# A change to a kernel

A Trainium2 kernel in Tile. Each change is traced through the code before it is run; then its result is given, and at the end why.

## The inputs

From the reference program:

~~~python
D_MODEL = 1024
BATCH = 1
SEQ = 512
DEPTH = 1
CHUNK = 64
EPS = 1e-6
A_HEADS = 8
A_DK = 128
A_DV = 256
CONV_W = 4
B_HEADS = 4
B_DK = 256
B_DV = 512
ROPE_BASE = 10000.0
D_FF = 4 * D_MODEL
A_QK = A_HEADS * A_DK
A_V = A_HEADS * A_DV
B_QK = B_HEADS * B_DK
B_V = B_HEADS * B_DV
IN_SIZES = (A_QK, A_QK, A_V, A_V, A_HEADS, A_HEADS, B_QK, B_QK, B_V, B_V, D_MODEL, D_MODEL)
D_IN = sum(IN_SIZES)
GRID_W = 64
HEAD_DIM = 64
NA_HEADS = 8
NA_KH_MAX = 8
NA_KW = 16
NA_QBLK = 16
NA_BAND = 2 * NA_KW
NA_W = NA_HEADS * HEAD_DIM
GQA_HEADS = 8
GQA_KV_HEADS = 2
GQA_QBLK = 128
ROPE_THETA = 10000.0
GQA_Q_W = GQA_HEADS * HEAD_DIM
GQA_KV_W = GQA_KV_HEADS * HEAD_DIM
MEM_TOKENS = 256
MEM_HEADS = 4
MEM_HEAD_DIM = 128
MEM_W = MEM_HEADS * MEM_HEAD_DIM
N_BRANCH = 3
BRANCH_WIDTH = 512
GATE_W = N_BRANCH * D_MODEL
IN_W = 3 * NA_W + GQA_Q_W + 2 * GQA_KV_W + MEM_W + GATE_W
N_EXPERTS = 16
EC_CAPACITY_FACTOR = 2
D_FF_EXPERT = 1024
LN_EPS = 1e-5
RMS_EPS = 1e-6
NEG_INF = -1e30
def setup_inputs(seed=0):
    out = dict(first_inputs(seed))
    for name, value in second_inputs(seed + 1).items():
        if name != "x":
            out[name + "_2"] = value
    return out
def setup_inputs(seed=0):
    import zlib
    import numpy as np
    out = dict(_drawn_inputs(seed))
    spreads = {}
    factors = {'b_gate_2': 8.0,
     'na_rpb_2': 8.0,
     'gqa_q_gain_2': 8.0,
     'gqa_k_gain_2': 8.0,
     'ln2_b_2': 2.75}
    for name, (base, spread) in spreads.items():
        noise = np.random.default_rng([zlib.crc32(name.encode()), seed]).standard_normal(out[name].shape)
        drawn = base * np.exp(spread * noise) if base else spread * noise
        out[name] = __import__('jax').numpy.asarray(drawn.astype(out[name].dtype))
    for name, factor in factors.items():
        out[name] = (out[name] * factor).astype(out[name].dtype)
    return out
~~~

## The kernel

This version passes the check below. Parts that the changes do not touch are left out, as marked.

~~~python
import math
from contextlib import ExitStack
from itertools import chain, islice as take
import numpy as np
import concourse.bass as bass
import concourse.tile as tile
from concourse import bacc, bass_utils, mybir
F32 = mybir.dt.float32
F32R = mybir.dt.float32r
I32 = mybir.dt.int32
U32 = mybir.dt.uint32
AF = mybir.ActivationFunctionType
OP = mybir.AluOpType
AX = mybir.AxisListType
PSUM = bass.MemoryType.PSUM
P = 128
D = 1024
T = 512
EPS = 1e-6
LN_EPS = 1e-5
ALPHA = 2.0 ** 0.25
NE = 16
CAP = 64
def units_t(w):
    k, n = w.shape
    return np.ascontiguousarray(
        w.reshape(k // 1024, 8, P, n // P, P).transpose(3, 0, 2, 1, 4)
    ).reshape(n // P, k // 1024, P, 1024)
def units_o(w, kb=2):
    k, n = w.shape
    c = 1024 // kb
    return np.ascontiguousarray(
        w.reshape(k // (kb * P), kb, P, n // c, c).transpose(3, 0, 2, 1, 4)
    ).reshape(n // c, k // (kb * P), P, 1024)
def cols(v):
    return np.ascontiguousarray(np.asarray(v).reshape(-1, P).T)
# ... lines 37 to 137 left out
class Builder:
    def __init__(self, tc, d, out, dump=None):
        self.tc, self.nc, self.d, self.out = tc, tc.nc, d, out
        self.dump = dump or (lambda name, ap: None)
    def load(self, pool, name, shape, src=None, eng=None, dtype=F32, tag=None, bufs=None):
        t = pool.tile(shape, dtype, name=name, tag=tag or name, bufs=bufs)
        src = self.d[name] if src is None else src
        dst = t if len(shape) == len(src.shape) else t.rearrange(
            {3: "p a b -> p (a b)", 4: "p a b c -> p (a b c)"}[len(shape)])
        (eng or self.nc.scalar).dma_start(dst, src)
        return t
    def unit(self, src, pool=None, bufs=None):
        nc = self.nc
        if pool is not None:
            raw = self.wp.tile([P, 1024], F32, name="raw", tag="raw", bufs=self.RAW)
            nc.sync.dma_start(raw, src)
            hi = pool.tile([P, 1024], F32R, name="rhi", tag="rhi", bufs=bufs)
            lo = pool.tile([P, 1024], F32R, name="rlo", tag="rlo", bufs=bufs)
# ... lines 156 to 158 left out
        raw = self.wp.tile([P, n], F32, name="raw", tag="raw", bufs=self.RAW)
        nc.sync.dma_start(raw, src)
        hi = self.wp.tile([P, n], F32R, name="whi", tag="whi", bufs=self.SPL)
        nc.scalar.copy(hi, raw)
        lo = self.wp.tile([P, n], F32R, name="wlo", tag="wlo", bufs=self.SPL)
# ... lines 164 to 166 left out
    def mm3(self, ps, a, b, start, stop):
        mm = self.nc.tensor.matmul
        mm(ps, a[0], b[0], start=start, stop=False)
        mm(ps, a[0], b[1], start=False, stop=False)
        mm(ps, a[1], b[0], start=False, stop=stop)
    @staticmethod
    def blk(x, k):
        return tuple(t[k] if isinstance(t, list) else t[:, k] for t in x)
    def proj_t(self, srcs, x, n=T):
        ps = self.pp.tile([P, T], F32, name="mm", tag="mm")[:, :n]
        for g, src in enumerate(srcs):
            hi, lo = self.unit(src)
            for k in range(8):
                s = slice(k * P, k * P + P)
                self.mm3(ps, (hi[:, s], lo[:, s]), self.blk(x, g * 8 + k), g == 0 and k == 0,
                         g == len(srcs) - 1 and k == 7)
        return ps
    @staticmethod
    def tok(x, k, tb):
        return tuple(t[tb][:, k] if isinstance(t, list) else t[:, k, tb * P:tb * P + P] for t in x)
    def proj_o(self, srcs, x, k0=0, kb=2, nt=4, last=True):
        n = 1024 // kb
        ps = [self.pp.tile([P, T], F32, name="mm", tag="mm")[:, :n] for _ in range(nt)]
        for g, src in enumerate(srcs):
            hi, lo = self.unit(src)
            for tb in range(nt):
                for k in range(kb):
                    s = slice(k * n, k * n + n)
                    kk = k0 + g * kb + k
                    self.mm3(ps[tb], self.tok(x, kk, tb), (hi[:, s], lo[:, s]),
                             g == 0 and k == 0, g == len(srcs) - 1 and k == kb - 1)
        return ps
    def rsqrt(self, src, n):
        nc = self.nc
        v = nc.vector
        i0 = self.sm.tile([P, n], I32, name="rsi", tag="rsi")
        y = self.sm.tile([P, n], F32, name="rsy", tag="rsy")
        a = self.sm.tile([P, n], F32, name="rsa", tag="rsa")
        v.tensor_scalar(i0, src.bitcast(I32), 1, None, op0=OP.logical_shift_right)
        v.tensor_scalar(y.bitcast(I32), i0, -1.0, float(0x5F3759DF), op0=OP.mult, op1=OP.add)
        if n == 1:
            half = self.sm.tile([P, 1], F32, name="rsh", tag="rsh")
# ... lines 209 to 217 left out
    def split(self, hi, lo, full):
        self.nc.scalar.copy(hi, full)
        self.nc.vector.tensor_tensor(lo, full, hi.bitcast(F32), OP.subtract)
    def rows_rstd(self, x, n, eps, mean):
        nc = self.nc
        ss = self.sm.tile([P, 4], F32, name="ss", tag="ss")
        for tb in range(4):
            j = self.wk.tile([P, 1024], F32, name="junk", tag="junk", bufs=1)
            nc.scalar.activation(j[:, :n], x[:, tb], AF.Square, accum_out=ss[:, tb:tb + 1])
        nc.vector.tensor_scalar(ss, ss, 1.0 / mean, eps, op0=OP.mult, op1=OP.add)
        return self.rsqrt(ss, 4)
    def layer1(self):
# ... lines 230 to 232 left out
        with tc.tile_pool(name="l1c", bufs=1, reuse_waits="tile") as cp:
            xn = cp.tile([P, 8, T], F32R, name="xnhi"), cp.tile([P, 8, T], F32R, name="xnlo")
            with tc.tile_pool(name="xin", bufs=1, side="right", reuse_waits="tile") as xp:
# ... lines 236 to 239 left out
                self.wbh = [cp.tile([P, 8, 16], F32R, name="wb" + c) for c in "hl"]
                for tb in (0, 2):
                    ss = self.sm.tile([P, 2], F32, name="ssx", tag="ssx")
                    for j in range(2):
                        t = self.wk.tile([P, 1024], F32, name="junk", tag="junk", bufs=1)
# ... lines 245 to 253 left out
            oa_d = self.dp.tile([P, 16, T], F32, name="oa_d")
            gate_d = self.dp.tile([P, 16, T], F32, name="gate_d")
            zb_d = self.dp.tile([P, 16, T], F32, name="zb_d")
            ob_d = self.dp.tile([P, 16, T], F32, name="ob_d")
            ya_d = self.dp.tile([P, 8, T], F32, name="ya_d")
            side = self.side_units(xn, gate_d, zb_d)
            self.rv = {h: cp.tile([P, 4, T], F32, name="rv", tag="rv", bufs=2) for h in range(2)}
            with tc.tile_pool(name="oan", bufs=1, reuse_waits="tile") as op:
# ... lines 262 to 264 left out
            bp = brb.enter_context(tc.tile_pool(name="brb", bufs=1, side="right", reuse_waits="tile"))
            near = self.near(bp, 4)
            self.retention(xn, ncols, ob_d, near, zb_d, side, cp)
            ob = self.spooled(brb.enter_context(
                tc.tile_pool(name="brb2", bufs=1, side="right", reuse_waits="tile")), ob_d, 12, near)
# ... lines 270 to 275 left out
        def late(name):
            return self.late.enter_context(
                tc.tile_pool(name=name, bufs=1, side="right", reuse_waits="tile"))
        with tc.tile_pool(name="l1m", bufs=1, reuse_waits="tile") as cp:
            mg = cp.tile([P, 8, T], F32R, name="mghi"), cp.tile([P, 8, T], F32R, name="mglo")
            def merge_in(i, ps):
                def get(src, tag):
                    t = self.wk.tile([P, T], F32, name=tag, tag=tag, bufs=2)
                    nc.gpsimd.dma_start(t, src)
                    return t
                ga, gb, ya = get(gate_d[:, i], "cy"), get(gate_d[:, 8 + i], "ct"), get(ya_d[:, i], "sd")
                v.scalar_tensor_tensor(ya, ga, 1.0, ya, op0=OP.add, op1=OP.mult)
                v.scalar_tensor_tensor(gb, gb, 1.0, ps, op0=OP.add, op1=OP.mult)
                v.tensor_tensor(ya, ya, gb, OP.add)
                act.activation(mg[0][:, i], ya, AF.Copy, scale=0.5)
                v.scalar_tensor_tensor(mg[1][:, i], ya, 0.5, mg[0][:, i].bitcast(F32),
                                       op0=OP.mult, op1=OP.subtract)
# ... lines 293 to 297 left out
            x1 = cp.tile([P, 4, D], F32, name="x1")
            self.x2_d = self.dp.tile([T, D], F32, name="x2_d")
            self.mk = lp.tile([P, 4, 256], F32, name="mk")
            self.mv = lp.tile([P, 2, T], F32, name="mv")
# ... lines 302 to 304 left out
            self.x2t = lp.tile([P, 8, T], F32R, name="x2hi"), lp.tile([P, 8, T], F32R, name="x2lo")
            self.mlp(x1, mg)
    def branch_a(self, xn, oa_d, near, ya_d, side):
        w = self.d["w_bra"]
        with self.tc.tile_pool(name="bra", bufs=1, reuse_waits="tile") as bp:
            oa = self.spooled(bp, oa_d, 14, near)
            for _ in side:
                pass
            for i in range(8):
                self.to_dram(ya_d[:, i], self.proj_t([w[i, 0], w[i, 1]], oa))
    def to_dram(self, dst, ps):
        t = self.wk.tile([P, T], F32, name="sd", tag="sd", bufs=2)
        self.nc.scalar.copy(t, ps)
        self.nc.gpsimd.dma_start(dst, t)
    def spooled(self, pool, src, n, near=((), ())):
        nc = self.nc
        out = [], []
        tiles = [[pool.tile([P, min(2, n - i), T], F32R, name="sp%s%d" % (c, i)) for c in "hl"]
                 for i in range(0, n, 2)]
        for i, (hi, lo) in enumerate(tiles):
            m = hi.shape[1]
            t = pool.tile([P, 2, T], F32, name="spraw", tag="spraw", bufs=3)[:, :m]
# ... lines 327 to 332 left out
    def near(self, pool, n):
        return [[pool.tile([P, T], F32R, name="near%s%d" % (c, i)) for i in range(n)] for c in "hl"]
    def put_block(self, dst, i, near, t):
        n = i - (dst.shape[1] - len(near[0]))
        if n < 0:
            self.nc.gpsimd.dma_start(dst[:, i], t)
        else:
            self.split(near[0][n], near[1][n], t)
    def mem_in(self, mem):
        for i in range(2):
            t = self.wp.tile([P, 4, 256], F32, name="raw", tag="raw", bufs=self.RAW)
            self.nc.sync.dma_start(t, self.d["memt"][:, i * 1024:i * 1024 + 1024].rearrange("p (a b) -> p a b", a=4))
            self.split(mem[0][:, 4 * i:4 * i + 4], mem[1][:, 4 * i:4 * i + 4], t)
    def row(self, pool, i, eng=None):
        t = pool.tile([P, D], F32, name="row%d" % i, tag="row%d" % i)
        (eng or self.nc.scalar).dma_start(t, self.d["n_rows"][i:i + 1, :].to_broadcast([P, D]))
        return t
    def sumsq(self, acc, parts):
        nc = self.nc
        s = self.sm.tile([P, len(parts)], F32, name="sq_p", tag="sq_p")
        for i, p in enumerate(parts):
            j = self.wk.tile([P, 1024], F32, name="junk", tag="junk", bufs=1)
            nc.scalar.activation(j[:, :p.shape[1]], p, AF.Square, accum_out=s[:, i:i + 1])
        if len(parts) == 2:
            nc.vector.tensor_tensor(acc, s[:, 0:1], s[:, 1:2], OP.add)
            return acc
        return s
    def rstd(self, parts, n, eps):
        nc = self.nc
        s = self.sm.tile([P, 1], F32, name="rst", tag="rst")
        s = self.sumsq(s, parts)
        nc.vector.tensor_scalar(s, s, 1.0 / n, eps, op0=OP.mult, op1=OP.add)
        return self.rsqrt(s, 1)
    def rows_to_cols(self, x, tb, dst):
        nc = self.nc
        ts = slice(tb * P, tb * P + P)
        for b in range(0, 8, 4):
            ps = self.pp.tile([P, T], F32, name="tp", tag="g").rearrange("p (b c) -> p b c", b=4)
            for j in range(4):
                nc.tensor.transpose(ps[:, j], x[:, (b + j) * P:(b + j) * P + P], self.ident)
            nc.scalar.copy(dst[0][:, b:b + 4, ts], ps)
            nc.vector.tensor_tensor(dst[1][:, b:b + 4, ts], ps, dst[0][:, b:b + 4, ts].bitcast(F32),
                                    OP.subtract)
    def resident(self, srcs, pool, bufs):
        return [self.unit(s, pool, bufs) for s in srcs]
    def out_tb(self, units, x, tb, n=512):
        ps = self.pp.tile([P, T], F32, name="mm", tag="mm")
        m = 2 * len(units)
        for kk in range(m):
            hi, lo = units[kk // 2]
            s = slice(kk % 2 * 512, kk % 2 * 512 + 512)
            self.mm3(ps, self.tok(x, kk, tb), (hi[:, s], lo[:, s]), kk == 0, kk == m - 1)
        return ps
    def mix1(self, mg, x1):
        nc, d = self.nc, self.d
        v = nc.vector
        with self.tc.tile_pool(name="mix", bufs=1, reuse_waits="tile") as mp:
            w = [self.resident([d["w_o"][c, g] for g in range(4)], mp, 8) for c in range(2)]
            post, pre = self.row(mp, 0), self.row(mp, 6)
            mem = mp.tile([P, 8, 256], F32R, name="memhi"), mp.tile([P, 8, 256], F32R, name="memlo")
# ... lines 393 to 395 left out
            for tb in range(4):
                ps = [self.out_tb(w[c], mg, tb) for c in range(2)]
                r = self.rstd(ps, float(D), EPS)
                for c in range(2):
                    s = slice(c * T, c * T + T)
                    t = self.wk.tile([P, T], F32, name="sd", tag="sd", bufs=2)
# ... lines 402 to 404 left out
                t = mp.tile([P, D], F32, name="hrow", tag="hrow", bufs=1)
# ... lines 406 to 411 left out
    def mlp(self, x1, hn):
        tc, nc, d = self.tc, self.nc, self.d
        v, act = nc.vector, nc.scalar
        with tc.tile_pool(name="mlp", bufs=1, reuse_waits="tile") as mp:
            ah, al = self.x2t
            acc = mp.tile([P, 4, D], F32, name="acc")
            post = self.row(mp, 1)
            for f in range(4):
                for i in range(8):
                    ps = self.proj_t([d["w_up"][f * 8 + i, 0]], hn)
                    t = self.wk.tile([P, T], F32, name="cy", tag="cy", bufs=2)
# ... lines 423 to 451 left out
    def retention(self, xn, ncols, ob_d, near, zb_d, side, cp):
        tc, nc, d = self.tc, self.nc, self.d
        with tc.tile_pool(name="ret", bufs=1, reuse_waits="tile") as rp:
            rope = self.load(rp, "rope", [P, 2, T])
            nbh = rp.tile([P, 16], F32, name="nbh")
# ... lines 457 to 460 left out
            for h in range(4):
                nxt = {}
                fill = [self.ret_proj(h + 1, xn, nxt, rp, rope)] if h < 3 else []
                if h in (1, 2):
                    self.rv[h + 1] = cp.tile([P, 4, T], F32, name="rv", tag="rv", bufs=2)
# ... lines 466 to 469 left out
    def ret_proj(self, h, xn, cur, rp, rope):
# ... lines 471 to 473 left out
        for n, base in (("q", 0), ("k", 8)):
            o = [[rp.tile([P, T], F32R, name="r%s%d%s" % (n, i, c)) for c in "hl"] for i in range(2)]
# ... lines 476 to 479 left out
            for i, (c1, c2, op) in enumerate(((cos, sin, OP.subtract), (sin, cos, OP.add))):
                t = [rp.tile([P, T], F32, name="rt", tag="rt", bufs=4) for _ in range(2)]
# ... lines 482 to 486 left out
    def ret_v(self, h, xn):
        ps = self.proj_o([self.d["w_vb"][h, g] for g in range(4)], xn)
        for tb in range(4):
            self.nc.scalar.copy(self.rv[h][:, tb], ps[tb])
        yield
    def ret_head(self, h, cur, ob_d, near, zb_d, rp, nbh):
# ... lines 493 to 496 left out
        for b in range(4):
            z = rp.tile([P, T], F32, name="rz", tag="rz", bufs=4)
            nc.gpsimd.dma_start(z, zb_d[:, 4 * h + b])
            zs.append(z)
        dec = rp.tile([P, T], F32, name="dec", tag="dec", bufs=2)
        nc.scalar.dma_start(dec, self.d["ret"][:, h * T:h * T + T])
        vs = [rp.tile([P, 4, T], F32R, name="rv" + c) for c in "hl"]
# ... lines 504 to 506 left out
        for i in range(4):
            n = T - i * P
            ps = pp.tile([P, T], F32, name="rs", tag="g")
# ... lines 510 to 512 left out
            t = rp.tile([P, T], F32, name="rt", tag="rt", bufs=4)
            v.tensor_tensor(t[:, :n], ps[:, :n], dec[:, :n], OP.mult)
            pt.append([rp.tile([P, T], F32R, name="pt%d%s" % (i, c)) for c in "hl"])
            self.split(pt[i][0][:, :n], pt[i][1][:, :n], t[:, :n])
        yield
        o = rp.tile([P, 4, T], F32, name="ro", tag="ro", bufs=1)
        for j in range(4):
            ps = pp.tile([P, T], F32, name="rp", tag="g")
# ... lines 521 to 529 left out
        for b in range(4):
            ps = pp.tile([P, T], F32, name="rt_p", tag="g")
            for j in range(4):
                pe.transpose(ps[:, j * P:j * P + P], o[:, j, b * P:b * P + P], self.ident)
            t = self.wk.tile([P, T], F32, name="sd", tag="sd", bufs=2)
# ... lines 535 to 537 left out
    def side_units(self, xn, gate_d, zb_d):
        nc, d = self.nc, self.d
        for i in range(32):
            ps = self.proj_t([(d["w_gb"] if i < 16 else d["w_gate"])[i % 16, 0]], xn)
            t = self.wk.tile([P, T], F32, name="sd", tag="sd", bufs=2)
            nc.scalar.activation(t, ps, AF.Tanh, scale=0.5)
            if i < 16:
                nc.vector.scalar_tensor_tensor(t, t, 1.0, ps, op0=OP.add, op1=OP.mult)
            nc.gpsimd.dma_start((zb_d if i < 16 else gate_d)[:, i % 16], t)
            yield
    def gdn(self, xn, ncols, oa_d, near, side):
        tc, nc, d, pp = self.tc, self.nc, self.d, self.pp
        v, act, pe = nc.vector, nc.scalar, nc.tensor
        NT = 4
        with tc.tile_pool(name="gdn", bufs=1, reuse_waits="tile") as gp:
            adt = gp.tile([P, 16], F32, name="adt")
# ... lines 554 to 560 left out
            nah = gp.tile([P, 2], F32, name="nah")
            v.tensor_scalar(nah, ncols[:, 0:2], 0.5, None, op0=OP.mult)
            ones = gp.tile([P, P], F32, name="ones")
            v.memset(ones, 1.0)
            zero = gp.tile([P, T], F32, name="sq", tag="sq")
            v.memset(zero, 0.0)
            l_d = [self.dp.tile([NT, P * P + P], F32, name="l_d%d" % i) for i in range(2)]
            t_d = [self.dp.tile([NT, P * P + P], F32, name="t_d%d" % i) for i in range(2)]
            for t in t_d:
                nc.gpsimd.dma_start(self.whole(t), zero.rearrange("p (t c) -> p t c", t=NT))
            g_d = self.dp.tile([8, T], F32, name="g_d")
            wbh = self.wbh
            bps = pp.tile([P, T], F32, name="bd", tag="mm")[:16]
            for k in range(8):
                self.mm3(bps, (wbh[0][:, k], wbh[1][:, k]), (xn[0][:, k], xn[1][:, k]), k == 0, k == 7)
            bds = gp.tile([16, T], F32, name="bds")
            act.copy(bds, bps)
            bd = pp.tile([P, T], F32, name="bdt", tag="g")
# ... lines 579 to 581 left out
            def sm(name):
                return gp.tile([P, 8, NT], F32, name=name)
# ... lines 584 to 587 left out
            ea = gp.tile([P, 8], F32, name="ea")
# ... lines 589 to 601 left out
            gps = pp.tile([P, T], F32, name="gps", tag="g")
            pe.matmul(gps[:, 0:32], cum, gf, start=True, stop=True)
            pe.matmul(gps[:, 32:64], ones, gf, start=True, stop=True)
            gt = pp.tile([P, T], F32, name="gt", tag="g")[:8]
            for tb in range(NT):
                pe.matmul(gt[:, tb * P:tb * P + P], g[:, :, tb], cum, start=True, stop=True)
            gts = gp.tile([8, T], F32, name="gts")
# ... lines 609 to 635 left out
    def merge(main, fill, every):
        n = 0
        for _ in main:
            n += 1
            if n % every == 0:
                next(fill, None)
        for _ in fill:
            pass
    def gdn_proj(self, h, xn, cur, gp, cw):
        d = self.d
        cur["kq"] = kq = gp.tile([P, 2, T], F32, name="kq", tag="kq", bufs=2)
        cur["v"] = vv = gp.tile([P, 2, T], F32, name="v", tag="v", bufs=2)
        cur["zs"] = []
        for u, dst in ((8 + h, kq[:, 0]), (h, kq[:, 1]), (16 + 2 * h, vv[:, 0]), (17 + 2 * h, vv[:, 1])):
            self.conv_silu(self.proj_t([d["w_qkvz"][u, 0]], xn), cw[:, u], dst)
            yield
    def gdn_z(self, h, xn, cur, gp):
        nc, d = self.nc, self.d
        for e in range(2):
            zp = self.proj_t([d["w_qkvz"][32 + 2 * h + e, 0]], xn)
            zt = self.wk.tile([P, T], F32, name="ct", tag="ct", bufs=2)
            nc.scalar.activation(zt, zp, AF.Tanh, scale=0.5)
            zs = gp.tile([P, T], F32, name="zs", tag="zs", bufs=2)
            nc.vector.scalar_tensor_tensor(zs, zt, 1.0, zp, op0=OP.add, op1=OP.mult)
            cur["zs"].append(zs)
            yield
    def conv_silu(self, ps, cwb, out, bufs=2):
        v, act = self.nc.vector, self.nc.scalar
        y = self.wk.tile([P, T], F32, name="cy", tag="cy", bufs=bufs)
        t = self.wk.tile([P, T], F32, name="ct", tag="ct", bufs=bufs)
        act.activation(y, ps, AF.Copy, scale=cwb[:, 3:4])
        for s in (1, 2, 3):
            v.scalar_tensor_tensor(y[:, s:], ps[:, :T - s], cwb[:, 3 - s:4 - s], y[:, s:],
                                   op0=OP.mult, op1=OP.add)
        act.activation(t, y, AF.Tanh)
        v.scalar_tensor_tensor(out, t, 1.0, y, op0=OP.add, op1=OP.mult)
    @staticmethod
    def whole(t):
        return bass.AP(tensor=t.tensor, offset=t.offset, ap=[[P, P], [P * P + P, 4], [1, P]])
    def gdn_head(self, h, cur, oa_d, near, gp, cw, nah, dmask, lev, eye, ones, beta, gc, egc, egl, ld,
# ... lines 676 to 678 left out
        NT = 4
        dk = 128
        ident = self.ident
        def tl(name, shape, bufs=1):
            return gp.tile(shape, F32, name=name, tag=name, bufs=bufs)
        def ps4(name):
            return pp.tile([P, T], F32, name=name, tag="g").rearrange("p (t c) -> p t c", t=NT)
        def bc(col, n):
            return col.unsqueeze(2).to_broadcast([P, NT, n])
        kq, vv = cur["kq"], cur["v"]
        k, q = kq[:, 0], kq[:, 1]
        gb = tl("gb", [P, NT, P], 2)
# ... lines 691 to 694 left out
        ss = self.sm.tile([P, 8], F32, name="ss8", tag="ss8")
        for tb in range(NT):
            j = self.wk.tile([P, 1024], F32, name="junk", tag="junk", bufs=1)
# ... lines 698 to 700 left out
        st = pp.tile([P, T], F32, name="st", tag="g")
# ... lines 702 to 723 left out
        for tb in range(NT):
            if tb % 2 == 0:
                kk = pp.tile([P, T], F32, name="kk", tag="g").rearrange("p (t a c) -> p t a c", t=2, a=2)
# ... lines 727 to 733 left out
        def diag(t):
            return bass.AP(tensor=t.tensor, offset=t.offset, ap=[[16 * P + 16, 32], [P, 16], [1, 16]])
# ... lines 736 to 792 left out
        for tb in range(NT):
            if tb % 2 == 0:
                ups = pp.tile([P, T], F32, name="ups", tag="g")
# ... lines 796 to 808 left out
        S = None
        for tb in range(NT):
            po = pp.tile([P, T], F32, name="po", tag="g")
# ... lines 812 to 817 left out
            if tb < 3:
                ps2 = pp.tile([P, T], F32, name="ps2", tag="g")[:, :256]
# ... lines 820 to 829 left out
            S = S2
            yield
        ss = self.sm.tile([P, 4], F32, name="ss", tag="ss")
        for tb in range(NT):
            j = self.wk.tile([P, 1024], F32, name="junk", tag="junk", bufs=1)
# ... lines 835 to 843 left out
        for e in range(2):
# ... lines 845 to 847 left out
            oa = self.wk.tile([P, T], F32, name="sd", tag="sd", bufs=2)
# ... lines 849 to 852 left out
    def layer2(self):
        tc, nc, d = self.tc, self.nc, self.d
        v = nc.vector
        with tc.tile_pool(name="l2", bufs=1, reuse_waits="tile") as cp:
            y_d = self.dp.tile([P, 12, T], F32, name="y_d")
            gate_d = self.dp.tile([P, 24, T], F32, name="gate2_d")
# ... lines 859 to 864 left out
            with tc.tile_pool(name="yt", bufs=1, reuse_waits="tile") as bp:
# ... lines 866 to 870 left out
                self.acc = self.right("acc").tile([P, 4, D], F32, name="acc")
                self.x3_d = self.dp.tile([T, D], F32, name="x3_d")
                for tb in range(4):
                    nc.gpsimd.dma_start(self.acc[:, tb], self.x2_d[tb * P:tb * P + P])
                mp = self.late.enter_context(
                    tc.tile_pool(name="mg2", bufs=1, side="right", reuse_waits="tile"))
                mg = tuple(zip(*[[mp.tile([P, 8, P], F32R, name="mg%s%d" % (c, tb)) for c in "hl"]
# ... lines 878 to 883 left out
    def right(self, name):
        return self.keep.enter_context(self.tc.tile_pool(name=name, bufs=1, side="right", reuse_waits="tile"))
    def attention(self, yt, gates):
# ... lines 887 to 889 left out
        with tc.tile_pool(name="att", bufs=1, reuse_waits="tile") as ap:
            self.ap = ap
            cur = {}
            with tc.tile_pool(name="na", bufs=1, reuse_waits="tile") as self.np:
# ... lines 894 to 897 left out
            with tc.tile_pool(name="gqa", bufs=1, reuse_waits="tile") as self.np:
# ... lines 899 to 901 left out
    def na_proj(self, x, cur):
        nc, d, ap = self.nc, self.d, self.ap
        q = cur["nq"] = self.np.tile([P, 4, T], F32, name="nq")
        k = cur["nk"] = self.np.tile([P, 4, T], F32, name="nk")
        vb = cur["nv"] = self.np.tile([P, 8, T], F32, name="nv")
        vd = self.dp.tile([T, T], F32, name="vna_d")
        ps = self.proj_o([d["v_v"][0, g] for g in range(4)], x)
        for tb in range(4):
            t = self.wk.tile([P, T], F32, name="sd", tag="sd", bufs=2)
# ... lines 911 to 925 left out
    def softmax_tail(self, p, sums, n):
        nc = self.nc
        r = self.sm.tile([P, n], F32, name="smr%d" % n, tag="smr%d" % n)
        nc.vector.reciprocal(r, sums)
        for i in range(n):
            nc.vector.tensor_scalar(p[:, i], p[:, i], r[:, i:i + 1], None, op0=OP.mult)
    def out_rows(self, y_d, blk, ps, view=None):
        nc = self.nc
        o = t = self.wk.tile([P, T], F32, name="sd", tag="sd", bufs=2)
        if view:
            o, ps = view(t), ps.rearrange("p (c r q) -> p c r q", r=8, c=4)
        nc.scalar.copy(o, ps)
        self.put_block(y_d, blk, self.ynear, t)
    def na_heads(self, j, cur, yt):
# ... lines 940 to 943 left out
        pv = pp.tile([P, T], F32, name="npv", tag="g")
        for o in range(2):
            h = 2 * j + o
            rows = slice(o * 64, o * 64 + 64)
            bias = self.np.tile([P, 3, 256], F32, name="nb", tag="nb", bufs=2)
            nc.gpsimd.dma_start(bias.rearrange("p a b -> p (a b)"), self.d["nabias"][h])
            p = ap.tile([P, 4, 256], F32, name="np", tag="np", bufs=2)
            mx = self.sm.tile([P, 4], F32, name="nmx", tag="nmx")
            sums = self.sm.tile([P, 4], F32, name="nsum", tag="nsum")
            for cb in range(4):
                if cb % 2 == 0:
                    ps = pp.tile([P, T], F32, name="ns", tag="g").rearrange("p (a c) -> p a c", a=2)
# ... lines 956 to 968 left out
            pt = self.np.tile([P, 2, T], F32, name="npt", tag="npt", bufs=2)
            for hf in range(2):
                tp = pp.tile([P, T], F32, name="ntp", tag="g")
# ... lines 972 to 981 left out
    def gqa_proj(self, x, cur):
        nc, d, ap, np_ = self.nc, self.d, self.ap, self.np
        v, act, pe = nc.vector, nc.scalar, nc.tensor
        raw = np_.tile([P, 4, 10, 64], F32, name="gqk")
        vg = cur["gv"] = ap.tile([P, 4, 2, 64], F32, name="gv")
        qt = cur["gq"] = ap.tile([P, 8, T], F32R, name="gq")
        kt = cur["gk"] = ap.tile([P, 4, T], F32R, name="gk")
        gain = np_.tile([P, 10, 64], F32, name="gains")
# ... lines 990 to 1001 left out
        ms = np_.tile([P, 40], F32, name="gms")
        for tb in range(4):
            j = self.wk.tile([P, 1024], F32, name="junk", tag="junk", bufs=1)[:, :640]
# ... lines 1005 to 1010 left out
        for tb in range(4):
# ... lines 1012 to 1018 left out
            m = [np_.tile([P, 10, 32], F32, name="gm", tag="gm", bufs=4) for _ in range(4)]
# ... lines 1020 to 1025 left out
            parts = np_.tile([P, 12, 2, 64], F32R, name="gparts", tag="gparts")
# ... lines 1027 to 1034 left out
            for i in range(3):
                tp = self.pp.tile([P, T], F32, name="gqp", tag="g")
# ... lines 1037 to 1041 left out
    def gqa_heads(self, j, cur, yt):
        nc, pp, ap = self.nc, self.pp, self.ap
        v, act, pe = nc.vector, nc.scalar, nc.tensor
        pts = [self.np.tile([P, 4, T], F32, name="gpt", tag="gpt", bufs=4) for _ in range(2)]
        for qb in range(4):
            qs = slice(qb * P, qb * P + P)
            for o in range(2):
                ps = pp.tile([P, T], F32, name="gs", tag="g")
                for i in range(2):
                    pe.matmul(ps, cur["gq"][:, 2 * j + o, qs], cur["gk"][:, 2 * o + i], start=i == 0, stop=i == 1)
                nm = self.sm.tile([P, 1], F32, name="gnm", tag="gnm")
                sums = self.sm.tile([P, 1], F32, name="gsum", tag="gsum")
                v.tensor_reduce(nm, ps, AX.X, OP.max, negate=True)
                p = self.np.tile([P, 1, T], F32, name="gp", tag="gp", bufs=3)
                act.activation(p[:, 0], ps, AF.Exp, bias=nm, accum_out=sums)
                self.softmax_tail(p, sums, 1)
                tp = pp.tile([P, T], F32, name="gtp", tag="g")
# ... lines 1059 to 1062 left out
        pv = pp.tile([P, T], F32, name="gpv", tag="g")
# ... lines 1064 to 1069 left out
    def qm_proj(self, x, cur):
        q = cur["mq"] = self.np.tile([P, 4, T], F32, name="mq")
        for j in range(4):
            self.nc.scalar.activation(q[:, j], self.proj_t([self.d["v_qm"][j, 0]], x), AF.Copy,
                                      scale=128.0 ** -0.5)
            yield
    def mem_head(self, j, cur, yt):
        nc, pp, ap = self.nc, self.pp, self.ap
        v, act, pe = nc.vector, nc.scalar, nc.tensor
        p = ap.tile([P, 4, 256], F32, name="np", tag="np", bufs=2)
        nm = self.sm.tile([P, 4], F32, name="nmx", tag="nmx")
        sums = self.sm.tile([P, 4], F32, name="nsum", tag="nsum")
        for hf in range(2):
            ps = pp.tile([P, T], F32, name="ms", tag="g").rearrange("p (a c) -> p a c", a=2)
# ... lines 1084 to 1094 left out
        pv = pp.tile([P, T], F32, name="mpv", tag="g")
        for m in range(2):
            tp = pp.tile([P, T], F32, name="mtp", tag="g")
            for qb in range(4):
                pe.transpose(tp[:, qb * P:qb * P + P], p[:, qb, m * P:m * P + P], self.ident)
            pt = self.np.tile([P, T], F32, name="mpt", tag="mpt", bufs=2)
# ... lines 1101 to 1104 left out
    def gates2(self, x, gate_d, bg):
        nc, d = self.nc, self.d
        for i in [br * 8 + b for b in range(8) for br in range(3)]:
            ps = self.proj_t([d["v_gate"][i, 0]], x)
            t = self.wk.tile([P, T], F32, name="sd", tag="sd", bufs=2)
            nc.scalar.activation(t, ps, AF.Tanh, bias=bg[:, i:i + 1], scale=0.5)
            nc.gpsimd.dma_start(gate_d[:, i], t)
            yield
    def merge2(self, yt, gate_d, mg):
        tc, nc, d = self.tc, self.nc, self.d
        v, act = nc.vector, nc.scalar
        for pr in range(4):
            un = [self.unit(d["v_br"][pr, i]) for i in range(3)]
            for o in range(2):
                b = 2 * pr + o
                s = None
                for br in range(3):
                    ps = self.pp.tile([P, T], F32, name="mm", tag="mm")
# ... lines 1123 to 1128 left out
                    t = self.wk.tile([P, T], F32, name="g2", tag=("cy", "ct", "sd")[br], bufs=2)
# ... lines 1130 to 1139 left out
    def mean_rstd(self, st):
        v = self.nc.vector
        n = st.shape[1]
        ag = self.sm.tile([P, n, 2], F32, name="bag", tag="bag")
        for i in range(n):
            v.bn_aggr(ag[:, i], st[:, i].rearrange("p a b -> p (a b)"))
        ve = self.sm.tile([P, n], F32, name="bve", tag="bve")
        v.tensor_scalar(ve, ag[:, :, 1], LN_EPS, None, op0=OP.add)
        return ag[:, :, 0], self.rsqrt(ve, n)
    def mix2(self, mg):
        tc, nc, d = self.tc, self.nc, self.d
        v, act, pe = nc.vector, nc.scalar, nc.tensor
        self.afft = self.rt.tile([48, 256], F32, name="afft")
        v.memset(self.afft, 0.0)
        with tc.tile_pool(name="mix2", bufs=1, reuse_waits="tile") as mp:
# ... lines 1155 to 1158 left out
            st = mp.tile([P, 4, 2, 6], F32, name="st")
            lf = mp.tile([P, 4, 16], F32, name="lf")
# ... lines 1161 to 1164 left out
            lg = [self.pp.tile([P, T], F32, name="lg", tag="g") for _ in range(2)]
            lg = [lg[tb // 3][:, tb * 16:tb * 16 + 16] for tb in range(4)]
            norm = {}
            def logits(tb, h):
                tp = self.pp.tile([P, T], F32, name="tp", tag="g")
                for i in range(4):
                    c0 = h * T + i * P
                    pe.transpose(tp[:, i * P:i * P + P], self.acc[:, tb, c0:c0 + P], self.ident)
                xt = mp.tile([P, 4, P], F32, name="x3t", tag="x3t", bufs=3)
                act.copy(xt, tp.rearrange("p (a b) -> p a b", a=4))
                for i in range(4):
                    k = 4 * h + i
                    pe.matmul(lg[tb], xt[:, i], wg[:, k], start=k == 0, stop=k == 7)
            def add(tb, ps):
                x = self.acc[:, tb, T:]
                v.scalar_tensor_tensor(x, x, ALPHA, ps, op0=OP.mult, op1=OP.add)
                v.bn_stats(st[:, tb, 1], x)
                mu, r = self.mean_rstd(st[:, tb:tb + 1])
                nb = self.sm.tile([P, 1], F32, name="nb", tag="lnb")
                v.scalar_tensor_tensor(nb, mu, -1.0, r, op0=OP.mult, op1=OP.mult)
                norm[tb] = r, nb
            def fix(tb):
                r, nb = norm[tb]
                t = self.sm.tile([P, 16], F32, name="lt", tag="lt")
                v.scalar_tensor_tensor(t, cg, nb, cb, op0=OP.mult, op1=OP.add)
                v.scalar_tensor_tensor(lf[:, tb], lg[tb], r, t, op0=OP.mult, op1=OP.add)
            def rows(tb):
                x, (r, nb) = self.acc[:, tb], norm[tb]
                for h in range(2):
                    hs = slice(h * T, h * T + T)
                    act.activation(x[:, hs], x[:, hs], AF.Identity, bias=nb, scale=r)
                    (v if tb < 2 else nc.gpsimd).tensor_tensor(x[:, hs], x[:, hs], g[:, hs], OP.mult)
                    nc.gpsimd.tensor_tensor(x[:, hs], x[:, hs], b[:, hs], OP.add)
                nc.gpsimd.dma_start(self.x3_d[tb * P:tb * P + P], x)
# ... lines 1199 to 1214 left out
            nm = mp.tile([P, 4], F32, name="rnm")
            sums = mp.tile([P, 4], F32, name="rsum")
            af = mp.tile([P, 4, 16], F32, name="af")
# ... lines 1218 to 1225 left out
            tp = self.pp.tile([P, T], F32, name="tp", tag="g")
            for tb in range(4):
                rows = slice(tb // 2 * 32, tb // 2 * 32 + 16)
                c0 = tb % 2 * P
                pe.matmul(tp[rows, c0:c0 + P], af[:, tb], self.ident, start=True, stop=True)
            for i in range(2):
                rows = slice(i * 32, i * 32 + 16)
                v.tensor_copy(self.afft[rows], tp[rows, :256])
    def router(self, mp, wr, lc):
        v, pe = self.nc.vector, self.nc.tensor
        one = mp.tile([P, 1], F32, name="one")
        v.memset(one, 1.0)
        wg, wb = (mp.tile([P, 8, 16], F32, name="w" + c) for c in "gb")
        part = mp.tile([P, 2, 16], F32, name="part")
# ... lines 1240 to 1242 left out
        ps = self.pp.tile([P, T], F32, name="cc", tag="g")
        pe.matmul(ps[:, 0:32], one.to_broadcast([P, P]), part.rearrange("p a b -> p (a b)"), start=True, stop=True)
        c = mp.tile([P, 32], F32, name="cgb")
        v.tensor_copy(c, ps[:, 0:32])
        return wg, c[:, 0:16], c[:, 16:32]
    def slab(self):
        i = self.slabs % sum(self.RING)
        self.slabs += 1
        for pool, n in zip(self.ew, self.RING):
            if i < n:
                return pool.tile([P, 2048], F32, name="ew", tag="ew", bufs=n)
            i -= n
    def expert_weights(self, e):
        nc, d = self.nc, self.d
        wg, wd = [], []
        for k in range(8):
            wg.append(self.slab())
            nc.sync.dma_start(wg[k], d["w_gu"][e, k * P:k * P + P])
        for q in range(4):
            wd.append(self.slab().rearrange("p (two n) -> p two n", two=2))
            src = d["w_ed"][e, q * 256:q * 256 + 256].rearrange("(two p) n -> p two n", two=2)
            if e == NE - 1 and q == 3:
                for i in range(2):
                    nc.sync.dma_start(wd[q][:, i], src[:, i])
            else:
                nc.sync.dma_start(wd[q], src)
        return wg, wd
    def expert_rows(self, xp, pp, gi, pair):
        nc = self.nc
        xs = xp.tile([P, D], F32, name="xs", tag="xs")
        nc.gpsimd.indirect_dma_start(
            xs, None, self.x3_d, bass.IndirectOffsetOnAxis(ap=gi[:, pair:pair + 1], axis=0))
        xst = xp.tile([P, 8, P], F32, name="xst", tag="xst")
        for h in range(2):
            tp = pp.tile([P, T], F32, name="tp", tag="tp", bufs=3)
            for i in range(4):
                c0 = (4 * h + i) * P
                nc.tensor.transpose(tp[:, i * P:i * P + P], xs[:, c0:c0 + P], self.ident)
            nc.scalar.copy(xst[:, 4 * h:4 * h + 4], tp.rearrange("p (a b) -> p a b", a=4))
        return xst
    def top_tokens(self, xp, pp, flip, other):
        nc = self.nc
        v, pe = nc.vector, nc.tensor
        vals = xp.tile([48, 2, CAP], F32, name="vals")
        idx = xp.tile([48, CAP], U32, name="idx")
        off = xp.tile([48, 1], F32, name="off")
# ... lines 1289 to 1291 left out
        def find(r, src):
            s = slice(r * 8, r * 8 + 8)
            v.max_index(idx[:, s], vals[:, 0, s], src)
            nc.gpsimd.tensor_scalar(vals[:, 1, s], idx[:, s], off, None, op0=OP.add)
# ... lines 1296 to 1305 left out
        ps = pp.tile([P, T], F32, name="rt", tag="tp", bufs=3)
        ps2 = pp.tile([P, T], F32, name="rt", tag="tp", bufs=3)
        late = xp.tile([64, 2, 16], F32, name="late")
        for i in range(2):
            pe.matmul(ps2[:64, 64 + i * 16:80 + i * 16], vals[32:48, i], self.ident[32:48, 32:48],
                      start=True, stop=True)
        v.tensor_copy(late.rearrange("p a b -> p (a b)"), ps2[:64, 64:96])
        for o in range(2):
            rows = slice(o * 64, o * 64 + 64)
            for i in range(2):
                pe.matmul(ps[rows, i * 8:i * 8 + 8], vals[:16, i], self.ident[:16, o:16:2], start=True, stop=True)
        for o in range(2):
            rows = slice(o * 64, o * 64 + 64)
            pe.matmul(ps2[rows, 0:16], flip[:, rows], late[:, :, o::2], start=True, stop=True)
        for o in range(2):
            rows = slice(o * 64, o * 64 + 64)
            for i in range(2):
                pe.matmul(ps[rows, 16 + i * 16:32 + i * 16], vals[:16, i], self.ident[:16, :16], start=True, stop=True)
        pe.matmul(ps2[:, 16:48], flip, late.rearrange("p a b -> p (a b)"), start=True, stop=True)
        rv = xp.tile([P, 48], F32, name="rv")
        t = xp.tile([P, 2, 16], F32, name="pick")
        gi = xp.tile([P, 8], I32, name="gi")
        gate = xp.tile([P, 16], F32, name="gate")
        idf = xp.tile([P, 16], F32, name="idf")
        si = xp.tile([P, 1], I32, name="si")
        def merged(out, c, n):
            val, num = slice(c, c + n), slice(c + n, c + 2 * n)
            v.tensor_copy(rv[:, c:c + 2 * n], ps2[:, c:c + 2 * n])
            v.tensor_tensor(t[:, 0, :n], ps[:, val], rv[:, val], OP.is_ge)
            v.tensor_tensor(t[:, 1, :n], ps[:, num], rv[:, num], OP.subtract)
            v.tensor_tensor(t[:, 0, :n], t[:, 0, :n], t[:, 1, :n], OP.mult)
            v.tensor_tensor(out, t[:, 0, :n], rv[:, num], OP.add)
# ... lines 1338 to 1344 left out
    def experts(self):
# ... lines 1346 to 1348 left out
        with ExitStack() as pools:
            def pool(name, **kw):
                return pools.enter_context(tc.tile_pool(name=name, bufs=1, reuse_waits="tile", **kw))
            w2, sp, w3, xp, w5, w6 = (pool(n) for n in ("ew2", "exs", "ew3", "ex", "ew5", "ew6"))
            w4 = pool("ew4", side="right")
            pp = pools.enter_context(tc.tile_pool(name="ps4", bufs=1, space=PSUM))
            self.ew += [w6, w2, w4, w3, w5]
            self.slabs = 0
            iota = self.load(sp, "iota", [P, T], eng=nc.sync)
            flip = self.load(sp, "flip", [64, P], eng=nc.sync)
            gate, idf, gi, si = self.top_tokens(
                sp, pp, flip, xp.tile([48, 256], F32, name="afft2", tag="at"))
            ws = [self.expert_weights(0)]
            xsts = [self.expert_rows(xp, pp, gi, 0)]
            for e in range(NE):
                oh = xp.tile([P, T], F32 if e == NE - 1 else F32R, name="oh", tag="oh")
                v.tensor_scalar(oh, iota, idf[:, e:e + 1], None, op0=OP.is_equal)
                wg, wd = ws.pop(0)
                if e < NE - 1:
                    ws.append(self.expert_weights(e + 1))
                if e == NE - 1:
                    fin, own, half, own_ps = self.final_rows(xp, pp, oh, g2, b2, spare)
                sl = slice(e % 2 * 64, e % 2 * 64 + 64)
                hg = pp.tile([P, T], F32, name="hg", tag="hg", bufs=2)
                hu = pp.tile([P, T], F32, name="hu", tag="hu", bufs=2)
# ... lines 1374 to 1381 left out
                if e % 2 and e < NE - 1:
                    xsts.append(self.expert_rows(xp, pp, gi, (e + 1) // 2))
                if e == NE - 6:
                    rows = self.final_weights()
                    spare = self.slab()
                    pm = spare[:, 3 * T + 256:].rearrange("p (a b) -> p a b", a=2)
                    nc.gpsimd.dma_start(pm, d["pairs"])
                if e == NE - 3:
                    g2, b2 = self.spread(pp, *rows)
                sg = xp.tile([P, T], F32, name="sg", tag="sg")
                act.activation(sg, hg, AF.Silu)
                v.tensor_tensor(sg, sg, hu, OP.mult)
                tp = pp.tile([P, T], F32, name="tp", tag="tp", bufs=3)
                for i in range(4):
                    pe.transpose(tp[:, i * P:i * P + P], sg[:, i * P:i * P + P], self.ident)
                at = xp.tile([P, 4, P], F32, name="at", tag="at")
                act.copy(at, tp.rearrange("p (a b) -> p a b", a=4))
                dn = pp.tile([P, T], F32, name="dn", tag="dn")
# ... lines 1400 to 1405 left out
                if e == NE - 1:
                    self.last_rows(xp, pp, dn, gate[:, e:e + 1], si, pm, half, fin, own_ps)
                    break
                yh = xp.tile([P, T], F32R, name="yh", tag="at")
                yl = xp.tile([P, T], F32R, name="yl", tag="sg")
                act.activation(yh, dn, AF.Copy, scale=gate[:, e:e + 1])
                v.scalar_tensor_tensor(yl, dn, gate[:, e:e + 1], yh.bitcast(F32), op0=OP.mult, op1=OP.subtract)
                for tb in range(4):
                    for o in range(2):
                        hf = slice(o * 64, o * 64 + 64)
                        ps = pp.tile([P, T], F32, name="sc", tag="tp", bufs=3)
                        pe.matmul(ps, oh[hf, tb * P:tb * P + P], yh[hf], start=True, stop=False)
                        pe.matmul(ps, oh[hf, tb * P:tb * P + P], yl[hf], start=False, stop=True)
                        dst = acc[:, tb, o * T:o * T + T]
                        v.scalar_tensor_tensor(dst, dst, 1.0 if e else ALPHA, ps, op0=OP.mult, op1=OP.add)
    def final_weights(self):
        gb = self.slab()
        rows = gb[:4, 3 * T:]
        self.nc.gpsimd.dma_start(rows, self.d["n_rows"][4:6].rearrange("a (b c) -> (a b) c", b=2))
        return gb, rows
    def spread(self, pp, gb, rows):
        nc = self.nc
        for i in range(4):
            ps = pp.tile([P, T], F32, name="tp", tag="tp", bufs=3)
            nc.tensor.matmul(ps, self.ident[:4, i:i + 1].to_broadcast([4, P]), rows, start=True, stop=True)
            nc.scalar.copy(gb[:, i * T:i * T + T], ps)
        return gb[:, :D], gb[:, D:]
    def final_rows(self, xp, pp, oh, g, b, sp):
        nc = self.nc
        v, act, pe = nc.vector, nc.scalar, nc.tensor
        acc = self.acc
        def bank():
            return pp.tile([P, T], F32, name="tp", tag="tp", bufs=3)
# ... lines 1439 to 1445 left out
        def own(k):
            tb, o = divmod(k, 2)
            pe.matmul(own_ps[o * 64:o * 64 + 64], oht[:, tb],
                      acc[:, tb, o * T:o * T + T], start=tb == 0, stop=tb == 3)
# ... lines 1450 to 1452 left out
        st = xp.tile([P, 4, 2, 6], F32, name="fst")
# ... lines 1454 to 1457 left out
        nb = xp.tile([P, 4], F32, name="fnb")
        v.scalar_tensor_tensor(nb, mu, -1.0, r, op0=OP.mult, op1=OP.mult)
        fin = []
        for tb in range(4):
            if tb % 2 == 0:
                fin.append(self.slab().rearrange("p (a b) -> p a b", a=2))
            f = fin[-1][:, tb % 2]
            act.activation(f, acc[:, tb], AF.Identity, bias=nb[:, tb:tb + 1], scale=r[:, tb:tb + 1])
            v.tensor_tensor(f, f, g, OP.mult)
            nc.gpsimd.tensor_tensor(f, f, b, OP.add)
        return fin, own, half, own_ps
    def last_rows(self, xp, pp, dn, gate, si, pm, half, fin, own):
        nc = self.nc
        v, act, pe = nc.vector, nc.scalar, nc.tensor
        for tb in range(4):
            nc.sync.dma_start(self.out[tb * P:tb * P + P], fin[tb // 2][:, tb % 2])
        z = xp.tile([P, T], F32, name="z", tag="sg")
        act.copy(z, own)
        v.scalar_tensor_tensor(z, dn, gate, z, op0=OP.mult, op1=OP.add)
        zg = xp.tile([P, T], F32, name="zg", tag="at")
        nc.gpsimd.tensor_tensor(zg, z, half[:, 0], OP.mult)
        st = xp.tile([P, 6], F32, name="zst")
        ag = xp.tile([P, 2], F32, name="zag")
        v.bn_stats(st, z)
        v.bn_aggr(ag, st)
        ps = pp.tile([P, T], F32, name="tp", tag="tp", bufs=3)
        pe.matmul(ps[:, 0:2], pm[:, 0], ag, start=True, stop=True)
        pe.matmul(ps[:, 2:3], pm[:, 1], ag[:, 0:1], start=True, stop=True)
        q = xp.tile([P, 4], F32, name="zq")
        v.tensor_copy(q[:, 0:3], ps[:, 0:3])
        v.scalar_tensor_tensor(q[:, 3:4], q[:, 2:3], q[:, 2:3], q[:, 1:2], op0=OP.mult, op1=OP.add)
        v.tensor_scalar(q[:, 3:4], q[:, 3:4], LN_EPS, None, op0=OP.add)
        t = xp.tile([P, T], F32, name="zt", tag="oh")
# ... lines 1491 to 1497 left out
    def build(self):
        tc, nc = self.tc, self.nc
        self.RAW, self.SPL = 3, 3
        self.RING = 5, 3, 4, 4, 4, 1
        self.units = 0
        self.SIDE = (3, 3, 3, 2, 3, 2, 2, 2, 3)
        self.RSIDE = (2, 0, 0, 3)
        self.GATES = 5, 16
        with tc.tile_pool(name="const", bufs=1) as cp, \
                tc.tile_pool(name="small", bufs=4) as self.sm, \
                tc.tile_pool(name="dram", bufs=1, space=bass.MemoryType.DRAM) as self.dp, \
# ... lines 1509 to 1513 left out
    def dense(self):
        tc = self.tc
        with tc.tile_pool(name="psd", bufs=4, space=PSUM) as self.pp, \
                tc.tile_pool(name="wts", bufs=1, reuse_waits="tile") as self.wp, \
                ExitStack() as self.wkp:
            self.wk = self.wkp.enter_context(tc.tile_pool(name="work", bufs=1, reuse_waits="tile"))
            self.layer1()
            with self.late:
                self.dump("x2", self.x2_d)
                self.layer2()
                self.dump("x3", self.x3_d)
def build(arrays, dump=None):
    nc = bacc.Bacc("TRN2", target_bir_lowering=False, num_devices=1)
    d = {k: nc.dram_tensor(k, a.shape, mybir.dt.from_np(a.dtype), kind="ExternalInput").ap()
         for k, a in arrays.items()}
    out = nc.dram_tensor("out", (T, D), F32, kind="ExternalOutput").ap()
    with tile.TileContext(nc) as tc:
        b = Builder(tc, d, out, dump(nc) if dump else None)
        b.build()
    return nc
def kernel(**inputs):
    arrays = {**shape_constants(), **lay_out(inputs)}
    nc = build(arrays)
    r = bass_utils.run_bass_kernel_spmd(nc, [arrays], core_ids=[0])
    return r.results[0]["out"].reshape(1, T, D)
~~~

## The check

Each version is built for the chip and then run in the instruction-level simulator with its race detector on. The run must end, and the outputs must be finite and agree with the reference within bounds. A version can fail by a data race, a semaphore race, a deadlock, NaN or inf, wrong values, a read of memory that it has not written, or a refusal by the build. The simulator fills memory that was never written with NaN and refuses most reads of bytes that still belong to an earlier tile. Tile gives a tile its slot at its first write; tiles of one tag take their slots in the order in which the code first writes them, while other ready work may be reordered; a deadlock over slots is found when the kernel is built.

## Change 1, to the kernel above

~~~diff
--- before.py
+++ after.py
@@ -1250,7 +1250,7 @@
         self.slabs += 1
         for pool, n in zip(self.ew, self.RING):
             if i < n:
-                return pool.tile([P, 2048], F32, name="ew", tag="ew", bufs=n)
+                return pool.tile([P, 2048], F32, name="ew%d" % i, tag="ew%d" % i)
             i -= n
     def expert_weights(self, e):
         nc, d = self.nc, self.d
~~~

### Trace

1. The diff has one hunk, in `slab()`. `pool.tile([P, 2048], F32, name="ew", tag="ew", bufs=n)` becomes a tile with name and tag `"ew%d" % i` and no `bufs`. It touches every expert weight slab in SBUF, plus `gb`, `spare` and the two `fin` slabs. Shape, dtype, engines, semaphores and PSUM are untouched. `i` at that line is already reduced by `i -= n`, so it is the index inside one pool.

2. Space. `pool(name, **kw)` opens `ew2`, `ew3`, `ew4`, `ew5` and `ew6` with `bufs=1`. A pool of n slabs had one tag with n slots; now it has n tags with one slot each. Both come to n * 8192 bytes per partition, so there is no growth in those five. The pool that `self.ew` holds before `+=` is opened on lines left out, so its default is unseen. Nothing printed suggests a space refusal.

3. Index arithmetic. `self.RING = 5, 3, 4, 4, 4, 1` sums to 21. Ring positions 0-4, 5-7, 8-11, 12-15, 16-19 and 20 fall to the six pools. Slab s and slab s+21 always reach the same pool with the same local `i`, hence the same tag and now the same single slot. Before, a slab could take any free slot among its pool's n.

4. First trips. `self.slabs = 0`; `expert_weights(0)` makes eight `wg` and four `wd`, slabs 0-11. At e=0, `expert_weights(1)` makes 12-23. Slab 21 sits at position 0 and needs slab 0, `wg[0]` of expert 0. Does that block? Expert 0's weights are consumed in trip 0 and do not depend on expert 1, so slab 0 is released and the load proceeds. Closed for ordinary weights: 21 slabs back is always an earlier use, with a reader that does not need the new load.

5. Middle trip with long-lived slabs. At e=10, `expert_weights(11)` makes 132-143. Then `if e == NE - 6:` runs `rows = self.final_weights()`, whose `gb = self.slab()` is 144, and `spare = self.slab()` is 145. Modulo 21 these are positions 18 and 19, local 2 and 3 of the fifth pool, tags `ew2` and `ew3`. The hidden lines 1374-1381 precede this; a slab call there would shift the numbers but not the 21-step relation.

6. How long do they live? `g2, b2 = self.spread(pp, *rows)` at e=13 fills `gb` and returns views of it. They are read in `final_rows` at e=15 by `v.tensor_tensor(f, f, g, OP.mult)` and `nc.gpsimd.tensor_tensor(f, f, b, OP.add)`. `pm`, a view of `spare`, goes to `last_rows` at e=15. Neither slab can be released before the last trip.

7. Who next wants those positions? e=11 makes 146-157 for expert 12; e=12 makes 158-169 for expert 13. Slab 165 = 144 + 21 is the eighth of that batch, `wg[7]` of expert 13; slab 166 = 145 + 21 is its `wd[0]`. Slab 165 is in pool five, tag `ew2`, whose only slot holds `gb`. Its first write is `nc.sync.dma_start(wg[k], ...)`, which must wait for the release of `gb`.

8. Can `gb` be released without slab 165? Its last readers multiply `f` and add to it; `f` is produced by `act.activation(f, acc[:, tb], AF.Identity, ...)` in `final_rows`. That `acc` has been through `v.scalar_tensor_tensor(dst, dst, ...)` of experts 0 to 14, expert 13 included. Expert 13's `hg`/`hu` need its `w_gu` row blocks; the matmuls are on lines left out, but `wg[7]` holds rows 896-1023 of the 1024-row contraction. So slab 165 waits for `gb`, `gb` waits for trip 15, and trip 15 waits for slab 165. That is a cycle. `spare` and slab 166 form a second one through `wd[0]`.

9. Why did the old form escape? With four interchangeable slots, `gb` and `spare` held two while 163-166 rotated through the other two, freed as expert 13's earlier `wg` blocks were consumed. The shared tag with `bufs=n` supplied that freedom, and the change removes it.

10. Last trip: `fin` takes 194 and 195, positions 5 and 6, whose previous holders 173 and 174 are expert 14 weights, already consumed. No further fault there.

11. Weighing: the slot cycle at slab 165 holds on every schedule, because the dependency is on data and a single slot. It arises while slots are assigned at build, before any value is computed. No race or stale read comes ahead of it. The forecast is a deadlock.

Verdict before the run: it deadlocks (chance of passing: 3 in 100).

### Result

The version deadlocked.

~~~text
DeadlockException: Deadlock detected!
Tile oh_17810 (needed by I-17811, InstTensorScalarPtr from kernel.py::1365) is waiting for a slot of tag 'oh' (without tag= or offset=, a tile's tag is its name) of pool 'ex' (bufs=1); all of that tag's slots are held by oh_17658.
Tile xst_17722 (needed by I-17728, InstTensorCopy from kernel.py::1281) is waiting for a slot of tag 'xst' (without tag= or offset=, a tile's tag is its name) of pool 'ex' (bufs=1); all of that tag's slots are held by xst_17459.
Tile ew2_17551 (needed by I-17552, InstDMACopy from kernel.py::1260) is waiting for a slot of tag 'ew2' (without tag= or offset=, a tile's tag is its name) of pool 'ew3' (bufs=1); all of that tag's slots are held by ew2_17328.
Tile ew3_17553 (needed by I-17554, InstDMACopy from kernel.py::1268) is waiting for a slot of tag 'ew3' (without tag= or offset=, a tile's tag is its name) of pool 'ew3' (bufs=1); all of that tag's slots are held by ew3_17330.
Tile ew0_17824 (needed by I-17825, InstDMACopy from kernel.py::1260) is waiting for a slot of tag 'ew0' (without tag= or offset=, a tile's tag is its name) of pool 'ew5' (bufs=1); all of that tag's slots are held by ew0_17555.
Tile ew0_17826 (needed by I-17827, InstDMACopy from kernel.py::1260) is waiting for a slot of tag 'ew0' (without tag= or offset=, a tile's tag is its name) of pool 'ew1' (bufs=1); all of that tag's slots are held by ew0_17557.
Tile ew1_17828 (needed by I-17829, InstDMACopy from kernel.py::1268) is waiting for a slot of tag 'ew1' (without tag= or offset=, a tile's tag is its name) of pool 'ew1' (bufs=1); all of that tag's slots are held by ew1_17559.
Tile ew2_17830 (needed by I-17831, InstDMACopy from kernel.py::1268) is waiting for a slot of tag 'ew2' (without tag= or offset=, a tile's tag is its name) of pool 'ew1' (bufs=1); all of that tag's slots are held by ew2_17660.
[cut]
~~~

## Trying a fix

Steps 7 and 8 found this fault: ew2_17551, written at line 1260, is slab 165 waiting for gb, held as ew2_17328; ew3_17553, at line 1268, is slab 166 waiting for spare, held as ew3_17330. Both sit in pool ew3. The ring must skip kept positions.

~~~diff
--- before.py
+++ after.py
@@ -1246,7 +1246,8 @@
         v.tensor_copy(c, ps[:, 0:32])
         return wg, c[:, 0:16], c[:, 16:32]
-    def slab(self):
-        i = self.slabs % sum(self.RING)
-        self.slabs += 1
+    def slab(self, keep=False):
+        i = self.slabs.pop(0)
+        if not keep:
+            self.slabs.append(i)
         for pool, n in zip(self.ew, self.RING):
             if i < n:
@@ -1354,5 +1355,5 @@
             pp = pools.enter_context(tc.tile_pool(name="ps4", bufs=1, space=PSUM))
             self.ew += [w6, w2, w4, w3, w5]
-            self.slabs = 0
+            self.slabs = list(range(sum(self.RING)))
             iota = self.load(sp, "iota", [P, T], eng=nc.sync)
             flip = self.load(sp, "flip", [64, P], eng=nc.sync)
@@ -1384,5 +1385,5 @@
                 if e == NE - 6:
                     rows = self.final_weights()
-                    spare = self.slab()
+                    spare = self.slab(keep=True)
                     pm = spare[:, 3 * T + 256:].rearrange("p (a b) -> p a b", a=2)
                     nc.gpsimd.dma_start(pm, d["pairs"])
@@ -1420,5 +1421,5 @@
                         v.scalar_tensor_tensor(dst, dst, 1.0 if e else ALPHA, ps, op0=OP.mult, op1=OP.add)
     def final_weights(self):
-        gb = self.slab()
+        gb = self.slab(keep=True)
         rows = gb[:4, 3 * T:]
         self.nc.gpsimd.dma_start(rows, self.d["n_rows"][4:6].rearrange("a (b c) -> (a b) c", b=2))
~~~

Positions 18 and 19 leave the ring once gb and spare take them, so 19 one-slot positions rotate. A later expert's slab then reuses one from the current or an earlier expert, and each fin slab reuses one of expert 14's; none of those readers needs the new load. Space is unchanged. The risk is a left-out line that uses self.slabs as a number or takes more slabs, which looks unlikely given the message's positions. Chance of passing: 91 in 100.

The patched version passed the check.

The run confirms that the slot cycles are gone; the patched version was not run on a chip. The patch cures the fault: the single-slot tags stay, and no weight is queued behind `gb` or `spare`. It gives up positions 18 and 19 from trip 10 on, which those tiles held anyway. Tags outside the ring would also break both cycles, at 2 * 8192 more bytes per partition; whether SBUF has that room is not shown. The forecast that left-out lines neither use `self.slabs` as a number nor take slabs was a guess; the run contradicts nothing in it. No run tested either `keep=True` alone.

## Why change 1 failed

With `bufs=1` a tag has one slot, and a later tile of that tag cannot make its first write until the earlier tile is released after its last use. The code and the message both show this. If that last use depends on the later tile's data, no order exists. Before the change, `tag="ew", bufs=n` let the later tile take another slot of the same pool.

On a chip. The build stops while the instructions are being ordered, so no program exists and nothing reaches a chip.

The trace in hindsight. Steps 5 to 8 decided it: they rest on slabs outliving one turn of 21, and they hold when recounted.

Step 2 left the first pool's default open; the message lists pool `ew1` with bufs=1. Step 5 left open a slab call on omitted lines; the waiting tags, pool and load kinds match its count. Step 8 rested on omitted matmul lines for the use of `wg[7]` and `wd[0]`, though `w_gu` rows 896-1023 are plainly part of the product. The reading order of expert 13's blocks in step 9 is also on omitted lines. In the patched version `fin` reuses slabs of expert 14 other than those step 10 names, again already consumed.

To carry over. When a shared tag with n slots is split into n single-slot tags, list the tiles that outlive one turn of the ring, and check whether the next tile of the same tag is needed before the old one's last use.
